# A change to a kernel

A Trainium2 kernel in raw Bass. Each change is traced through the code before it is run; then its result is given, and at the end why.

## The inputs

From the reference program:

~~~python
D_MODEL = 1024
BATCH = 1
SEQ = 256
DEPTH = 1
HEAD_DIM = 64
RMS_EPS = 1e-6
NEG_INF = -1e30
ATTN_SCALE = HEAD_DIM ** -0.5
POOL_WIDTH = 512
POOL_GROUPS = 4
POOL_GROUP_DIM = POOL_WIDTH // POOL_GROUPS
POOL_WINDOWS = (2, 4, 8, 16)
SWA_Q_HEADS = 8
SWA_KV_HEADS = 2
SWA_GROUP = SWA_Q_HEADS // SWA_KV_HEADS
SWA_WINDOW = 128
SWA_BLOCK = 128
SWA_WIDTH = SWA_Q_HEADS * HEAD_DIM
SWA_KV_WIDTH = SWA_KV_HEADS * HEAD_DIM
MOBA_HEADS = 8
MOBA_BLOCK = 256
MOBA_TOPK = 3
MOBA_Q_CHUNK = 64
MOBA_WIDTH = MOBA_HEADS * HEAD_DIM
N_BRANCH = 3
IN_SIZES = (POOL_WIDTH, POOL_WIDTH,
            SWA_WIDTH, SWA_KV_WIDTH, SWA_KV_WIDTH, SWA_WIDTH,
            MOBA_WIDTH, MOBA_WIDTH, MOBA_WIDTH, MOBA_WIDTH,
            N_BRANCH * D_MODEL)
IN_WIDTH = sum(IN_SIZES)
N_FOX_HEADS = 8
N_SB_HEADS = 8
FOX_WIDTH = N_FOX_HEADS * HEAD_DIM
SB_WIDTH = N_SB_HEADS * HEAD_DIM
N_GROUPS = 4
EXPERTS_PER_GROUP = 4
N_EXPERTS = N_GROUPS * EXPERTS_PER_GROUP
TOP_K_EXPERTS = 2
N_MOD = 6
def setup_inputs(seed=0):
    out = dict(first_inputs(seed))
    for name, value in second_inputs(seed + 1).items():
        if name != "x":
            out[name + "_2"] = value
    return out
def setup_inputs(seed=0):
    import zlib
    import numpy as np
    out = dict(_drawn_inputs(seed))
    spreads = {}
    factors = {'sink_logits': 8.0,
     'ada_b_2': 3.33,
     'norm1_g_2': 8.0,
     'b_forget_2': 8.0,
     'norm2_g_2': 5.529,
     'router_group_b_2': 8.0,
     'router_expert_b_2': 8.0,
     'final_g_2': 2.802}
    for name, (base, spread) in spreads.items():
        noise = np.random.default_rng([zlib.crc32(name.encode()), seed]).standard_normal(out[name].shape)
        drawn = base * np.exp(spread * noise) if base else spread * noise
        out[name] = jnp.asarray(drawn.astype(out[name].dtype))
    for name, factor in factors.items():
        out[name] = (out[name] * factor).astype(out[name].dtype)
    return out
~~~

## The kernel

This version passes the check below. Parts that the changes do not touch are left out, as marked.

~~~python
from contextlib import ExitStack
import numpy as np
import concourse.bass as bass
from concourse import mybir
F32 = mybir.dt.float32
F32R = mybir.dt.float32r
I32 = mybir.dt.int32
ALU = mybir.AluOpType
ACT = mybir.ActivationFunctionType
X = mybir.AxisListType.X
LN_EXP, SILU_SET = "natural_log_exp_and_others", "silu_and_others"
P = 128
T = 256
TT = T // P
D = 1024
KD = D // P
HD = 64
W512 = 512
EPS = 1e-6
NEG = -1e30
N_MOD = 6
N_EXPERTS = 16
# ... lines 23 to 25 left out
SLOTS = 64
PAIRS = N_EXPERTS // 2
WINDOWS = (2, 4, 8, 16)
CHUNK = KD * W512
RING = 5
DOUBLED = 4
SPLIT = 4
# ... lines 33 to 291 left out
    places, before = [], {}
# ... lines 293 to 303 left out
    for m, (place, first_use) in enumerate(places):
# ... lines 305 to 339 left out
STEPS, CHUNKS = plan()
# ... lines 341 to 350 left out
def last_reader(chunk, first=False):
    if chunk[0] == "ada":
        at = max(i for i, s in enumerate(STEPS) if chunk in chunk_of(s))
# ... lines 354 to 365 left out
    return slots, loads, uses, sorted((at, s, held[s]) for s, at in enumerate(free))
SLOTS_OF_CHUNKS, LOADS_OF_SLOT, DENSE_LOADS, SLOTS_LEFT = place_chunks()
# ... lines 368 to 376 left out
NORMS = [s[1:] for s in STEPS if s[0] == "norm"]
# ... lines 378 to 380 left out
def two_block_kernel(nc, a, out):
# ... lines 382 to 386 left out
    with ExitStack() as ctx:
        def sb(name, shape, dt=F32):
            return ctx.enter_context(nc.sbuf_tensor(name, shape, dt))
        def sem(name):
            return ctx.enter_context(nc.semaphore(name))
        rounded = {}
        def two_names(name, shape):
            at = -(-nc.sbuf_base // 32) * 32
# ... lines 395 to 397 left out
        shared = dict(hT=[P, KD, T], work=[P, 6656], mixed=[P, 3, 4, T],
                      gates=[P, 24, T], fa_w=[P, KD, 8], fa_hi=[P, KD, 8], x_res=[P, TT, D],
                      sig=[P, 2, W512], fox_pick=[104, 8])
        ring = [two_names(f"ring{i}", [P, CHUNK]) for i in range(RING + 2)]
        hT, work, mixed, gates, fa_w, fa_hi, x_res, sig, fox_pick = (two_names(n, shape) for n, shape in shared.items())
        as_rounded = lambda ap: bass.AP(rounded[ap.tensor.name], ap.offset, ap.ap)
        was_rounded = lambda ap: as_rounded(ap).bitcast(F32)
        con = sb("con", [P, N_CON])
        vec = sb("vec", [P, N_VEC])
        gate_rows = sb("gate_rows", [P, 2, D])
        spare = sb("spare", [P, W512])
        attn = sb("attn", [P, 4, 384])
        score = attn[:, 0:2, :]
        probT = attn[:, 2:4, :]
# ... lines 412 to 417 stand in the diff
        aff = sb("aff", [P, 2, KD])
        pw = sb("pw", [P, 4, P])
        pick = sb("pick", [P, 20])
        rbias = sb("rbias", [P, 20])
        rt_w = sb("rt_w", [P, KD, 20])
# ... lines 423 to 434 left out
        tmp = attn[:, :, :].rearrange("p b n -> p (b n)")[:, D:D + W512]
# ... lines 436 to 453 left out
        actT = work[:, 3584:4096].rearrange("p (k s) -> p k s", k=4)
        y_pair = work[:, 4096:5120]
        y_high_pair = x_res[:, 1, :]
        slotT = [work[:, at:at + T] for at in (5120, 6136)]
# ... lines 458 to 463 left out
        fin2_g = gate_rows[:, 0, :]
        out_rows = work[:, 0:2048].rearrange("p (t d) -> p t d", t=TT)
        psum = ctx.enter_context(nc.psum_tensor("psum", [P, 8, W512], F32))
        bank = [psum[:, i, :] for i in range(8)]
# ... lines 468 to 473 stand in the diff
        def unit_bank_of(n):
            return unit_bank[n % 3] if n < n_late else bank[4 + (n - UNITS.index(("rank",))) % 4]
# ... lines 476 to 484 left out
        fin2_loaded = sem("fin2_loaded")
# ... lines 486 to 490 left out
        chunk_loaded = [sem(f"chunk_loaded{s}") for s in range(RING + 2)]
        odd_loaded = [sem(f"odd_loaded{j}") for j in range(DOUBLED)]
# ... lines 493 to 535 left out
        group_shifted = sem("group_shifted")
# ... lines 537 to 540 left out
        act_chain = sem("act_chain")
        onehot_ready = sem("onehot_ready")
# ... lines 543 to 548 stand in the diff
        combine_ready = sem("combine_ready")
        actT_done = sem("actT_done")
# ... lines 551 to 553 left out
        y_high_ready = sem("y_high_ready")
        down_done = sem("down_done")
        gated_ready = sem("gated_ready")
        gated_left = sem("gated_left")
# ... lines 558 to 564 stand in the diff
        means_ready = sem("means_ready")
        guesses_ready = sem("guesses_ready")
        scales_ready = sem("scales_ready")
        weighted = sem("weighted")
        residual_done = sem("residual_done")
        xn_lo_ready = sem("xn_lo_ready")
        left_ready = sem("left_ready")
        right_ready = sem("right_ready")
        stored = sem("stored")
# ... lines 574 to 578 left out
        def wait_chunk(eng, c):
            n = CHUNKS.index(c)
            eng.wait_ge(chunk_loaded[SLOTS_OF_CHUNKS[n][0]], 16 * LOADS_OF_SLOT[n])
            return slot(c)
        def wait_chunk_used(eng, c):
            if c[0] == "ada":
                eng.wait_ge(ada_done, ADA_ORDER.index((c[1], ADA_TILES - 1)) + 1)
            else:
                eng.wait_ge(unit_done, last_reader(c))
# ... lines 588 to 592 left out
        def dense_uses(s):
            return DENSE_LOADS[s] if s < RING else 0
        slot_of = lambda j: SLOTS_LEFT[j][1] if j < RING else j
        def high(c):
            return ring[RING + (SPLITS.index(c) + 1) % 2][:, :]
# ... lines 598 to 600 left out
            return high(c)[:, piece_of(c, q)]
        PAIR_LOADS = (("expert_w_gate_2", 0), ("expert_w_up_2", 0), ("expert_w_gate_2", 1),
# ... lines 603 to 614 stand in the diff
                if k < part.shape[1]:
                    return part[:, k, :]
                k -= part.shape[1]
        def pair_sem(j, odd):
            return odd_loaded[j] if odd and j < DOUBLED else chunk_loaded[slot_of(j)]
        def pair_loaded(eng, j, it, half, odd):
            if j >= DOUBLED:
                eng.wait_ge(pair_sem(j, odd), it * 16 + 16 * (dense_uses(slot_of(j)) + 1))
            elif odd:
# ... lines 624 to 630 stand in the diff
                sp.dma_start(x_res[:, t, :], x_in[t * P:(t + 1) * P, :]).then_inc(x_loaded[t], 16)
            def load_small():
                sp.dma_start(con[:, P:N_CON], a["con"][:, P:N_CON]).then_inc(con_loaded, 16)
                with nc.allow_non_contiguous_dma(reason="few bytes"):
                    sp.dma_start(pw[:, :, :], a["pool_w"][0].rearrange("g c d -> c g d")).then_inc(small_loaded, 16)
                    sp.dma_start(fa_w[:, :, :].rearrange("p k n -> p (k n)"), a["fa_w"]).then_inc(small_loaded, 16)
                    sp.dma_start(rt_w[:, :, :].rearrange("p k n -> p (k n)"), a["router_w"]).then_inc(small_loaded, 16)
            assert CHUNKS[0] == FIRST
            first = slot(FIRST).rearrange("p (k n) -> p k n", n=W512)
            for q in pieces(FIRST):
                rows = slice(q * KD // SPLIT, (q + 1) * KD // SPLIT)
                sp.dma_start(first[:, rows, :], chunk_source(FIRST)[:, rows, :]).then_inc(first_loaded[q], 16)
            for n, c in enumerate(CHUNKS):
                if n == 0:
                    continue
                if n == 3:
                    sp.dma_start(c_rows, a["c_rows"]).then_inc(c_loaded, 16)
                if n == RING:
                    load_small()
                at, held = SLOTS_OF_CHUNKS[n]
                if held:
                    wait_chunk_used(sp, held)
                src = chunk_source(c)
                dst = slot(c)[:, 0:src.shape[1] * src.shape[2]]
                sp.dma_start(dst.rearrange("p (k n) -> p k n", n=src.shape[2]), src)\
                  .then_inc(chunk_loaded[at], 16)
            def load_part(source, j, odd, i):
# ... lines 658 to 681 stand in the diff
                        ahead = 1 if which == downs else 2
                        load_some(r * PAIRS + pair + ahead, pair + ahead, (odd + ahead) % 2, which)
                for pair in range(2):
                    step(pair, pair, (gates_0, gates_1, downs))
                with sp.Fori(1, PAIRS // 2 - 1) as two_pairs:
# ... lines 687 to 689 left out
            def after(*u):
                sp.wait_ge(unit_done, UNITS.index(u) + 1)
            def slot_left(j):
                wait_chunk_used(sp, SLOTS_LEFT[j][2])
# ... lines 694 to 697 left out
            sp.wait_ge(scores_masked, 32)
# ... lines 699 to 702 left out
            sp.wait_ge(*evicted(("proj", "s", 1, 1)))
# ... lines 704 to 718 left out
            sp.wait_ge(xn_ready, len(XN_NORMS))
            load_first(1, 3, (2,))
            sp.dma_start(fin2_g, a["fin2"]).then_inc(fin2_loaded, 16)
            load_rest_of_round(0)
            sp.wait_ge(rounds_ready, 1)
# ... lines 724 to 732 stand in the diff
            sp.wait_ge(stored, 16 * 2 * TT)
        @block.tensor
        def _(pe):
            def product(out, a, b, start, stop):
                nc.tensor.matmul(out, a[0], b[0], start=start, stop=False, skip_group_check=True)
                nc.tensor.matmul(out, a[0], b[1], start=False, stop=False, skip_group_check=True)
# ... lines 739 to 741 left out
            def parts(c, width):
# ... lines 743 to 954 left out
            def residual(n):
                t, half = n // 2, n % 2
                return nc.tensor.matmul(out_bank[n], ident, x_res[:, t, half * W512:(half + 1) * W512], start=True, stop=True,
                                        skip_group_check=True)
# ... lines 959 to 1000 left out
            def scatter_part(odd, t, half, y):
                cols = slice(half * W512, (half + 1) * W512)
                return nc.tensor.matmul(out_bank[2 * t + half], as_rounded(slotT[odd][:, t * P:(t + 1) * P]),
                                        as_rounded(y[:, cols]), start=False, stop=True, skip_group_check=True)
# ... lines 1005 to 1013 left out
            def gather_part(b, q, low):
                for k in (2 * q, 2 * q + 1):
                    for t in range(TT):
                        x = xn_low[t] if low else xn_high[:, t, :]
                        last = nc.tensor.matmul(b[:, k % 2 * T:(k % 2 + 1) * T], as_rounded(x[:, k * P:(k + 1) * P]),
                                                as_rounded(onehot[:, t].rearrange("p e s -> p (e s)")),
                                                start=not low and k == 2 * q and t == 0, stop=low and t == TT - 1,
                                                skip_group_check=True)
# ... lines 1022 to 1034 left out
            def gate_up(it, group, odd, e):
                pair_loaded(pe, 2 * e, it, group, odd)
                pair_loaded(pe, 2 * e + 1, it, group, odd)
                for k in range(KD):
                    if e == 0 and k % 2 == 0:
                        pe.wait_ge(xg_ready[k // 2], group + 1)
                    for half in range(2):
                        last = nc.tensor.matmul(gu_bank[e][HD * half:HD * half + HD, :],
# ... lines 1043 to 1048 stand in the diff
                pe.wait_ge(act_ready, it * 2 + 2)
                for k in range(4):
                    last = nc.tensor.transpose(gu_bank[1][:, k * P:(k + 1) * P], act[:, k * P:(k + 1) * P], ident)
                last.then_inc(actT_done, 1)
            def down_part(b, at, odd, e, half, k):
                return nc.tensor.matmul(b[HD * at:HD * at + HD, :], actT[:, k, e * SLOTS:(e + 1) * SLOTS],
                                        pair_rows(4 + e, odd, k)[:, half * W512:(half + 1) * W512],
                                        start=k == 0, stop=k == 3, skip_group_check=True)
            def down(it, group, odd, e):
# ... lines 1058 to 1061 left out
                last.then_inc(down_done, 1)
# ... lines 1063 to 1071 left out
            def odd_pair(it, group):
                pe.wait_ge(gated_ready, it * 2 - 1)
# ... lines 1074 to 1076 left out
                pe.wait_ge(gated_ready, it * 2)
                gate_up(it, group, 1, 1)
                pe.wait_ge(y_ready, it * 2)
# ... lines 1080 to 1094 left out
            def even_pair(it, group):
                pe.wait_ge(gated_ready, it * 2 - 1)
                gate_up(it, group, 0, 0)
                pe.wait_ge(gated_ready, it * 2)
                gate_up(it, group, 0, 1)
                pe.wait_ge(y_ready, it * 2)
# ... lines 1101 to 1109 left out
            def last_pair(it, group, r):
                pe.wait_ge(gated_ready, it * 2 - 1)
                gate_up(it, group, 1, 0)
                pe.wait_ge(gated_ready, it * 2)
                gate_up(it, group, 1, 1)
                pe.wait_ge(y_ready, it * 2)
# ... lines 1116 to 1121 left out
                pair_loaded(pe, 4, it, group, 1)
                pair_loaded(pe, 5, it, group, 1)
# ... lines 1124 to 1149 stand in the diff
            with pe.Fori(0, rounds) as r:
                it, group = r * PAIRS, r * N_GROUPS
# ... lines 1152 to 1161 left out
        def _(act_e):
            links = [0]
            def link(ins):
                links[0] += 1
                ins.then_inc(act_chain, 1)
                act_e.wait_ge(act_chain, links[0])
# ... lines 1168 to 1173 left out
            def norm_half(n, t):
# ... lines 1175 to 1177 left out
                nc.scalar.activation(junk[:, 0:W512], x_res[:, t, 0:W512], ACT.Square,
                                     accum_out=stat[:, NORMS.index((n, t)), 6:7]).then_inc(half_sumsq_ready, 1)
                if n == 1:
                    act_e.wait_ge(weighted_ready, 2 * t + 1)
                    nc.scalar.activation(junk[:, W512:D], xn[:, t, 0:W512], ACT.Square,
                                         accum_out=stat[:, NORMS.index((2, t)), 6:7]).then_inc(half_sumsq_ready, 1)
            def norm(n, t):
# ... lines 1185 to 1195 left out
                at = W512 if n == 2 else 0
# ... lines 1197 to 1324 left out
            def xn_scaled(n, t):
                act_e.wait_ge(rstd_ready, t + 1)
                nc.scalar.activation(as_rounded(xn_high[:, t, :]), x_res[:, t, :], ACT.Identity,
                                     scale=stat[:, NORMS.index((n, t)), 7:8]).then_inc(xn_ready, 1)
# ... lines 1329 to 1340 left out
            for s in STEPS:
# ... lines 1342 to 1360 left out
                elif s[0] == "route":
                    act_e.wait_ge(group_shifted, 1)
                    nc.scalar.activation(rt[:, 100:140], rt[:, 100:140], ACT.Exp).then_inc(group_exp, 1)
            def xg_phase(group, q, b):
                act_e.wait_ge(gather_done, group * 4 + q + 1)
                for k in (2 * q, 2 * q + 1):
                    last = nc.scalar.activation(xg[:, k, :], b[:, k % 2 * T:(k % 2 + 1) * T], ACT.Identity,
                                                scale=aff[:, 1, k:k + 1], bias=mod[:, 6 + k // 4, k % 4:k % 4 + 1])
                last.then_inc(xg_ready[q], 1)
            def gated_silu(it):
                nc.scalar.preload_act_table_set(SILU_SET)
                for e in range(2):
                    act_e.wait_ge(gu_done, it * 2 + e + 1)
                    nc.scalar.activation(sil[e], gu_bank[e][0:HD, :], ACT.Silu).then_inc(silu_done, 1)
# ... lines 1375 to 1384 stand in the diff
                    xg_phase(group + 1, 0, x_bank[1])
                    xg_phase(group + 1, 2, x_bank[1])
                nc.scalar.preload_act_table_set(LN_EXP)
                act_e.wait_ge(scatter_done, it + 1)
                act_e.wait_ge(gated_ready, it * 2 + 1)
                act_e.wait_ge(gated_left, it + 1)
# ... lines 1391 to 1411 stand in the diff
                it, group = r * PAIRS, r * N_GROUPS
                for q in range(3):
                    xg_phase(group, q, FIRST_BANKS[q])
                pair_of(it, group, 0)
                with act_e.Fori(0, N_GROUPS - 1) as g:
# ... lines 1417 to 1426 stand in the diff
            links[0] += 1
            act_e.wait_ge(second_squared, 2)
# ... lines 1429 to 1440 stand in the diff
                if s[0] == "split" and not low_on_dve(*s[1:]):
# ... lines 1442 to 1444 left out
                    nc.gpsimd.tensor_tensor(as_rounded(w[:, piece]), w[:, piece], was_rounded(high_piece(c, q)), ALU.subtract)\
                      .then_inc(chunk_split_pool, 1)
        @block.vector
        def _(dve):
            v = nc.vector
            links = [0]
            def link(ins):
                links[0] += 1
                ins.then_inc(dve_chain, 1)
                dve.wait_ge(dve_chain, links[0])
# ... lines 1455 to 1459 left out
            def ada(c, j):
                tile = wait_chunk(dve, ("ada", c))[:, j * D:(j + 1) * D]
# ... lines 1462 to 1478 left out
            def weighted_half(t, half):
                cols = slice(half * W512, (half + 1) * W512)
# ... lines 1481 to 1514 left out
            def x1(t):
# ... lines 1516 to 1519 left out
                for half in range(2):
                    cols = slice(half * W512, (half + 1) * W512)
                    v.scalar_tensor_tensor(x_res[:, t, cols], x_res[:, t, cols], one[:, 7:8], fin_g[:, cols], ALU.mult, ALU.mult)\
                     .then_inc(x1_ready, 1)
            def scale(n, t):
# ... lines 1525 to 1542 left out
            def unit(n, u):
# ... lines 1544 to 1547 left out
                flat = lambda ap: ap.rearrange("p n t -> p (n t)")
# ... lines 1549 to 1557 left out
                if kind == "hT" and u[1] == 0:
                    _, _, t, half = u
                    rows, cols = slice(4 * half, 4 * half + 4), slice(t * P, (t + 1) * P)
# ... lines 1561 to 1590 left out
                elif kind == "proj":
                    _, br, t, half = u
                    place = dict(c=2, b=1, a=0, f=0, s=1)
                    at = lambda br: gate_tm[:, place[br], t, half * W512:(half + 1) * W512]
                    dve.wait_ge(gates_ready, sigmoids(8 * place[br], 1 if br in "abc" else 2))
# ... lines 1596 to 1616 left out
                elif kind == "pick":
# ... lines 1618 to 1623 left out
                    v.scalar_tensor_tensor(rt[:, 32 + 4 * t:36 + 4 * t], b[:, 0:4], rstd, rbias[:, 0:4], ALU.mult, ALU.add)
                    last = v.scalar_tensor_tensor(rt[:, 40 + 16 * t:56 + 16 * t], b[:, 4:20], rstd, rbias[:, 4:20], ALU.mult, ALU.add)
                elif kind == "rank":
                    pos = rt[:, 300:340].rearrange("p (t e) -> p t e", t=TT)
# ... lines 1628 to 1634 stand in the diff
                dve.wait_ge(*evicted(("fm", "ax", 1)))
                src = pool_x
                for i, w in enumerate(WINDOWS):
# ... lines 1638 to 1654 left out
            def y_split_low(br):
                dve.wait_ge(y_hi, Y_SPLITS.index(br) + 1)
                v.tensor_tensor(as_rounded(y_low[br]), y_low[br], was_rounded(y_high[br]), ALU.subtract).then_inc(y_split_done, 1)
            def fa_split():
                dve.wait_ge(fa_hi_ready, 1)
                v.tensor_tensor(as_rounded(fa_w[:, :, :]), fa_w[:, :, :], was_rounded(fa_hi[:, :, :]), ALU.subtract).then_inc(fa_split_done, 1)
            def mods(i):
# ... lines 1662 to 1664 left out
                v.scalar_tensor_tensor(aff[:, i, :], mod[:, c:c + 2, :].rearrange("p c j -> p (c j)"), 1.0, g,
                                       ALU.add, ALU.mult).then_inc(mods_ready, 1)
# ... lines 1667 to 1681 left out
            def probs(p):
# ... lines 1683 to 1685 left out
                pair = (2 * p, 2 * p + 1)
# ... lines 1687 to 1727 left out
            def logf():
# ... lines 1729 to 1741 left out
                v.tensor_copy(as_rounded(fox_split[HD + 32:HD + 40]), was_rounded(low_at)).then_inc(fox_split_done, 1)
# ... lines 1743 to 1758 left out
            def xn_lo(t):
# ... lines 1760 to 1764 left out
                v.scalar_tensor_tensor(as_rounded(xn_low[t]), x_res[:, t, :], stat[:, i, 7:8], was_rounded(xn_high[:, t, :]),
                                       ALU.mult, ALU.subtract).then_inc(xn_lo_ready, 1)
            def route():
                dve.wait_ge(*evicted(("pick", 1)))
                fours = TT + TT * 4
# ... lines 1770 to 1778 stand in the diff
                top = rt[:, 200:208]
                two = rt[:, 210:242].rearrange("p (n e) -> p n e", e=4)
                v.tensor_scalar(top, rt[:, 150:158], 0.5, None, ALU.is_lt)
# ... lines 1782 to 1787 stand in the diff
                gd, ed = shifted[:, 0:TT], shifted[:, TT:fours]
                top = rt[:, 200:208]
                two = rt[:, 210:242].rearrange("p (n e) -> p n e", e=4)
                dve.wait_ge(group_exp, 1)
                gsum, esum, f = rt[:, 250:252], rt[:, 254:262], rt[:, 264:272]
                v.tensor_reduce(gsum, gd, X, ALU.add)
                link(v.tensor_tensor(ed, ed, two, ALU.mult))
                link(v.tensor_reduce(esum, ed, X, ALU.add))
                v.reciprocal(gsum, gsum)
                link(v.reciprocal(f, esum))
                link(v.tensor_tensor(f, f, top, ALU.mult))
                link(v.tensor_tensor(f.rearrange("p (t g) -> p t g", t=TT), f.rearrange("p (t g) -> p t g", t=TT),
                                     gsum.unsqueeze(2).to_broadcast([P, TT, 4]), ALU.mult))
                comb = rt[:, 720:760].rearrange("p (t e) -> p t e", t=TT)
                for t in range(TT):
                    last = v.tensor_tensor(comb[:, t, 0:16].rearrange("p (g e) -> p g e", e=4), ed[:, 4 * t:4 * t + 4, :],
                                           f[:, 4 * t:4 * t + 4].unsqueeze(2).to_broadcast([P, 4, 4]), ALU.mult)
                link(last)
                link(v.tensor_copy(comb[:, :, 16:20], comb[:, :, 0:4]))
# ... lines 1807 to 1812 stand in the diff
                v.tensor_copy(n_rounds[:, :], rt[:, 348:349]).then_inc(rounds_ready, 1)
            pos = rt[:, 300:340].rearrange("p (t e) -> p t e", t=TT)
            comb = rt[:, 720:760].rearrange("p (t e) -> p t e", t=TT)
            iota = cs("iota").unsqueeze(1).unsqueeze(1).to_broadcast([P, TT, 4, SLOTS])
# ... lines 1817 to 1837 left out
            def slots_turned(it, odd):
# ... lines 1839 to 1842 left out
                v.tensor_scalar(as_rounded(slotT[odd]), turned, 0.0, None, ALU.not_equal).then_inc(slotT_ready, 1)
                dve.wait_ge(slotT_ready, it + 1)
            def next_group(group, it, two_pairs):
                dve.wait_ge(gather_done, group * 4 + 4)
                dve.wait_ge(combine_ready, it + 1)
                v.tensor_tensor(as_rounded(onehot), iota, columns(pos, two_pairs + 1, 4), ALU.is_equal).then_inc(onehot_ready, 1)
                dve.wait_ge(onehot_ready, group + 2)
            def gated_act(it):
                for e in range(2):
                    dve.wait_ge(silu_done, it * 2 + e + 1)
                    v.scalar_tensor_tensor(act[e * SLOTS:(e + 1) * SLOTS, :], sil[e], weight[HD:P, e:e + 1],
# ... lines 1854 to 1864 stand in the diff
                combined(it + 1, two_pairs * 2 + odd + 1, 1 - odd)
                gated_act(it)
# ... lines 1867 to 1869 left out
                for e in range(2):
                    dve.wait_ge(down_done, it * 2 + e + 1)
                    rows = slice(e * SLOTS, (e + 1) * SLOTS)
                    left = v.tensor_tensor(y_pair[rows, 0:W512], gu_bank[e][0:HD, :], gate_rows[0:HD, 1, 0:W512], ALU.mult)
                    if e == 1:
                        left.then_inc(gated_left, 1)
                    v.tensor_tensor(y_pair[rows, W512:D], gu_bank[e][HD:P, :], gate_rows[HD:P, 1, W512:D], ALU.mult)\
                     .then_inc(gated_ready, 1)
                    if odd and e == 0:
                        xg_phase(group + 1, 3, x_bank[0])
                for half in range(2):
                    y_low_half(it, half)
            def last_pair(it, group, r):
                next_group(group, it, N_GROUPS - 1)
# ... lines 1884 to 1896 stand in the diff
            rounds = dve.value_load(n_rounds[0:1, 0:1], min_val=1, max_val=T // SLOTS)
            with dve.Fori(0, rounds) as r:
                it, group = r * PAIRS, r * N_GROUPS
                slots_turned(it, 0)
                xg_phase(group, 3, FIRST_BANKS[3])
                pair_of(it, group, 0, 0)
                with dve.Fori(0, N_GROUPS - 1) as g:
# ... lines 1904 to 1923 stand in the diff
            v.tensor_tensor(scales, guesses, newton, ALU.mult).then_inc(scales_ready, 1)
            dve.wait_ge(scales_ready, 1)
            for t in range(TT):
                v.scalar_tensor_tensor(out_rows[:, t, W512:D], out_bank[2 * t + 1], scales[:, t:t + 1], fin2_g[:, W512:D],
# ... lines 1928 to 1935 left out
def chunk_weights(inp, c):
# ... lines 1937 to 1940 left out
    elif c[0] == "wout":
        w, at = inp[("w_out", "w_out_2")[c[1] - 1]], c[2] * W512
    elif c[0] == "bkv":
        return inp["w_in"][0][:, IN1["bkv"]:IN1["bkv"] + 256]
    elif c[0] in ("bq", "bz"):
        w = inp["w_in"][0][:, IN1[c[0]]:IN1[c[0]] + W512]
        return w.reshape(D, 2, 4, HD).transpose(0, 2, 1, 3).reshape(D, W512)
    elif c[0] in IN1 or c[0] in IN2:
        w, at = (inp["w_in"], IN1[c[0]]) if c[0] in IN1 else (inp["w_in_2"], IN2[c[0]])
    else:
        w, at = ((inp["w_in"], IN1["gate"]) if c[0][0] == "g" else (inp["w_in_2"], IN2["gate"]))
# ... lines 1952 to 1985 left out
~~~

## The check

Each version is built for the chip and then run in the instruction-level simulator with its race detector on. The run must end, and the outputs must be finite and agree with the reference within bounds. A version can fail by a data race, a semaphore race, a deadlock, NaN or inf, wrong values, a read of memory that it has not written, or a refusal by the build. The simulator fills memory that was never written with NaN and refuses most reads of bytes that still belong to an earlier tile.

## Change 1, to the kernel above

~~~diff
--- before.py
+++ after.py
@@ -412,6 +412,7 @@
         stat = sb("stat", [P, 10, 9])
         first_squares, squares = stat[:, 8, 0:2], stat[:, 8, 2:4]
         half_means, logs = stat[:, 8, 4:6], stat[:, 8, 6:8]
+        second_squares = stat[:, 7, 0:2]
         guesses, newton, scales, means = (stat[:, 9, at:at + 2] for at in (0, 2, 4, 6))
         hstat = sb("hstat", [P, 2, 12])
         mod = sb("mod", [P, 2 * N_MOD, 4])
@@ -468,6 +469,7 @@
         unit_bank, o_bank, score_bank, trans_bank = bank[0:3], bank[3], bank[4:6], bank[6:8]
         out_bank = bank[0:4]
         gu_bank, x_bank = bank[4:6], bank[6:8]
+        piece_bank = (bank[4], bank[5], bank[7])
         FIRST_BANKS = (bank[4], bank[7], bank[5], bank[7])
         norm_rows = psum[:, 4:6, :].rearrange("p h n -> p (h n)")
         n_late = UNITS.index(("wout", 2, 1, 0))
@@ -543,6 +545,7 @@
         pos_moved = sem("pos_moved")
         gather_done = sem("gather_done")
         xg_ready = [sem(f"xg_ready{q}") for q in range(4)]
+        gu_half = sem("gu_half")
         gu_done = sem("gu_done")
         silu_done = sem("silu_done")
         act_ready = sem("act_ready")
@@ -558,7 +561,7 @@
         y_ready = sem("y_ready")
         scatter_done = sem("scatter_done")
         part_done = [sem(f"part_done{t}") for t in range(TT)]
-        half_down = sem("half_down")
+        piece_down = sem("piece_down")
         first_squared = sem("first_squared")
         second_squared = sem("second_squared")
         half_means_ready = sem("half_means_ready")
@@ -603,12 +606,16 @@
                       ("expert_w_up_2", 1), ("expert_w_down_2", 0), ("expert_w_down_2", 1))
         def flat(ap):
             return ap.rearrange("p k t -> p (k t)")
-        odd_places = ([ring[RING + 1][:, :]], [flat(gates[:, 8:16, :]), flat(gates[:, 16:24, :])],
+        odd_places = ([ring[RING + 1][:, 0:CHUNK // 2], ring[RING + 1][:, CHUNK // 2:CHUNK]], [flat(gates[:, 8:16, :]), flat(gates[:, 16:24, :])],
                       [flat(hT[:, :, :]), mixed[:, 0:2].rearrange("p b k t -> p (b k t)")],
                       [flat(mixed[:, 2]), con[:, CON["mask_causal"].start:CON["mask_causal"].start + 2 * W512],
                        junk, spare[:, :], pw[:, :, :].rearrange("p g n -> p (g n)")])
         def pair_parts(j, odd):
-            places = odd_places[j] if odd and j < DOUBLED else [ring[slot_of(j)][:, :]]
+            whole = ring[slot_of(j)]
+            if j >= DOUBLED:
+                places = [whole[:, :]]
+            else:
+                places = odd_places[j] if odd else [whole[:, 0:CHUNK // 2], whole[:, CHUNK // 2:CHUNK]]
             return [c.rearrange("p (k n) -> p k n", n=W512 if j < 4 else D) for c in places]
         def pair_rows(j, odd, k):
             for part in pair_parts(j, odd):
@@ -624,7 +631,7 @@
                 n = 16 * len(odd_places[j])
                 eng.wait_ge(pair_sem(j, odd), half * n + n)
             else:
-                eng.wait_ge(pair_sem(j, odd), half * 16 + 16 * (dense_uses(slot_of(j)) + 1))
+                eng.wait_ge(pair_sem(j, odd), half * 32 + 16 * (dense_uses(slot_of(j)) + 2))
         @block.sync
         def _(sp):
             for t in range(TT):
@@ -658,24 +665,35 @@
                 places = pair_parts(j, odd)
                 at = sum(place.shape[1] for place in places[:i])
                 sp.dma_start(places[i], source[:, at:at + places[i].shape[1]]).then_inc(pair_sem(j, odd), 16)
-            def load(it, pair, odd, j):
-                if j < DOUBLED:
-                    sp.wait_ge(gu_done, it * 2 - 3 + j // 2)
-                else:
-                    sp.wait_ge(down_done, it * 2 - 1 + j - DOUBLED)
+            def expert_weights(pair, j):
                 name, e = PAIR_LOADS[j]
-                w = a[name][bass.ds(pair * 2 + e, 1)].rearrange("e p (k n) -> p (e k) n", n=W512 if j < 4 else D)
-                for i in range(len(pair_parts(j, odd))):
-                    load_part(w, j, odd, i)
+                return a[name][bass.ds(pair * 2 + e, 1)].rearrange("e p (k n) -> p (e k) n", n=W512 if j < 4 else D)
+            def load_down(it, pair, odd, j):
+                sp.wait_ge(down_done, it * 2 - 1 + j - DOUBLED)
+                load_part(expert_weights(pair, j), j, odd, 0)
+            def load_half(it, pair, odd, j, half):
+                sp.wait_ge((gu_half, gu_done)[half], it * 2 - 3 + j // 2)
+                at = 0
+                for i, place in enumerate(pair_parts(j, odd)):
+                    if at // (KD // 2) == half:
+                        load_part(expert_weights(pair, j), j, odd, i)
+                    at += place.shape[1]
             def load_first(odd, j, parts=(0,)):
+                if j < DOUBLED and not (odd and j):
+                    parts = (0, 1)
                 name, e = PAIR_LOADS[j]
                 w = a[name][2 * odd + e].rearrange("p (k n) -> p k n", n=W512 if j < 4 else D)
                 for i in parts:
                     load_part(w, j, odd, i)
             gates_0, gates_1, downs = (0, 1), (2, 3), (4, 5)
             def load_some(it, pair, odd, which):
-                for j in which:
-                    load(it, pair, odd, j)
+                if which == downs:
+                    for j in which:
+                        load_down(it, pair, odd, j)
+                else:
+                    for half in range(2):
+                        for j in which:
+                            load_half(it, pair, odd, j, half)
             def load_rest_of_round(r):
                 def step(pair, odd, order):
                     for which in order:
@@ -724,9 +742,13 @@
             rounds = sp.value_load(n_rounds[0:1, 0:1], min_val=1, max_val=T // SLOTS)
             with sp.If(rounds > 1):
                 with sp.Fori(1, rounds) as r:
-                    load_some(r * PAIRS, 0, 0, gates_0 + gates_1 + downs)
-                    load_some(r * PAIRS + 1, 1, 1, gates_0 + gates_1)
+                    for which in (gates_0, gates_1, downs):
+                        load_some(r * PAIRS, 0, 0, which)
+                    for which in (gates_0, gates_1):
+                        load_some(r * PAIRS + 1, 1, 1, which)
                     load_rest_of_round(r)
+            sp.wait_ge(left_ready, 1)
+            sp.dma_start(out[0][0:P, 0:W512], out_rows[:, 0, 0:W512]).then_inc(stored, 16)
             for t in range(TT):
                 sp.wait_ge(right_ready, t + 1)
                 sp.dma_start(out[0][t * P:(t + 1) * P, W512:D], out_rows[:, t, W512:D]).then_inc(stored, 16)
@@ -1043,6 +1065,8 @@
                                                 xg[:, k, (2 * odd + e) * SLOTS:(2 * odd + e + 1) * SLOTS],
                                                 pair_rows(2 * e + half, odd, k),
                                                 start=k == 0, stop=k == KD - 1, skip_group_check=True)
+                    if k == KD // 2 - 1:
+                        last.then_inc(gu_half, 1)
                 last.then_inc(gu_done, 1)
             def turn_act(it):
                 pe.wait_ge(act_ready, it * 2 + 1)
@@ -1124,26 +1148,35 @@
                 for k in range(4):
                     for e in range(2):
                         last = down_part(gu_bank[0], e, 1, e, 0, k)
-                last.then_inc(half_down, 1)
-                for k in range(4):
-                    for e in range(2):
-                        last = down_part(gu_bank[1], e, 1, e, 1, k)
-                        if k == 3:
-                            last.then_inc(down_done, 1)
-                    if k == 1:
+                last.then_inc(piece_down, 1)
+                def scatter_piece(c):
+                    cols = slice(W512 + (c - 1) * T, W512 + c * T)
+                    pe.wait_ge(gated_ready, it * 2 + c)
+                    for t in range(TT):
+                        if c == 2:
+                            pe.wait_ge(first_squared, r * (2 * TT) + TT + t + 1)
+                        nc.tensor.matmul(out_bank[2 * t + 1][:, (c - 1) * T:c * T], was_rounded(slotT[1][:, t * P:(t + 1) * P]), y_pair[:, cols],
+                                         start=False, stop=True, skip_group_check=True).then_inc(part_done[t], 1)
+                for c in (1, 2):
+                    for k in range(4):
+                        for e in range(2):
+                            at = W512 + (c - 1) * T
+                            last = nc.tensor.matmul(piece_bank[c][HD * e:HD * e + HD, 0:T], actT[:, k, e * SLOTS:(e + 1) * SLOTS],
+                                                    pair_rows(4 + e, 1, k)[:, at:at + T],
+                                                    start=k == 0, stop=k == 3, skip_group_check=True)
+                            if k == 3 and c == 2:
+                                last.then_inc(down_done, 1)
+                        if (c, k) == (2, 1):
+                            scatter_piece(1)
+                    if c == 1:
+                        last.then_inc(piece_down, 1)
                         pe.wait_ge(y_high_ready, it * 2 + 1)
                         for t in range(TT):
                             scatter_part(1, t, 0, y_high_pair)
-                    if k == 2:
                         pe.wait_ge(y_ready, it * 2 + 1)
                         for t in range(TT):
                             scatter_part(1, t, 0, y_pair).then_inc(part_done[t], 1)
-                pe.wait_ge(y_high_ready, it * 2 + 2)
-                for t in range(TT):
-                    scatter_part(1, t, 1, y_high_pair)
-                pe.wait_ge(y_ready, it * 2 + 2)
-                for t in range(TT):
-                    scatter_part(1, t, 1, y_pair).then_inc(part_done[t], 1)
+                scatter_piece(2)
             first_gathers(0)
             pe.wait_ge(rounds_ready, 1)
             rounds = pe.value_load(n_rounds[0:1, 0:1], min_val=1, max_val=T // SLOTS)
@@ -1375,10 +1408,10 @@
                 act_e.wait_ge(actT_done, it + 1)
                 nc.scalar.activation(actT.rearrange("p k s -> p (k s)"), gu_bank[1], ACT.Copy)\
                   .then_inc(actT_evicted, 1)
-            def y_high_half(half):
+            def y_high_half(half, n=1):
                 cols = slice(half * W512, (half + 1) * W512)
                 nc.scalar.activation(as_rounded(y_high_pair[:, cols]), y_pair[:, cols], ACT.Copy)\
-                  .then_inc(y_high_ready, 1)
+                  .then_inc(y_high_ready, n)
             def pair_of(it, group, odd):
                 gated_silu(it)
                 if odd:
@@ -1391,21 +1424,25 @@
                 y_high_half(0)
                 act_e.wait_ge(gated_ready, it * 2 + 2)
                 y_high_half(1)
-            def squares_of(t, half, sums):
-                return nc.scalar.activation((act, tmp)[t], out_bank[2 * t + half], ACT.Square, scale=D ** -0.5,
+            def squares_of(t, c, sums):
+                b = out_bank[2 * t] if c == 0 else out_bank[2 * t + 1][:, (c - 1) * T:c * T]
+                return nc.scalar.activation((act, tmp)[t][:, 0:b.shape[1]], b, ACT.Square, scale=D ** -0.5,
                                             accum_out=sums[:, t:t + 1])
             def last_pair(it, r):
                 gated_silu(it)
                 nc.scalar.preload_act_table_set(LN_EXP)
                 act_e.wait_ge(scatter_done, it + 1)
                 act_e.wait_ge(gated_left, it + 1)
-                y_high_half(0)
-                for t in range(TT):
-                    act_e.wait_ge(part_done[t], r * 2 + 1)
-                    squares_of(t, 0, first_squares).then_inc(first_squared, 1)
-                act_e.wait_ge(gated_ready, it * 2 + 2)
-                y_high_half(1)
-                act_e.wait_ge(first_squared, (r + 1) * TT)
+                y_high_half(0, 2)
+                for c, sums in enumerate((first_squares, second_squares)):
+                    for t in range(TT):
+                        act_e.wait_ge(part_done[t], r * 3 + c + 1)
+                        if c:
+                            act_e.wait_ge(first_squared, r * (2 * TT) + t + 1)
+                        elif t:
+                            act_e.wait_ge(weighted, r * TT + 1)
+                        squares_of(t, c, sums).then_inc(first_squared, 1)
+                act_e.wait_ge(first_squared, (r + 1) * (2 * TT))
             act_e.wait_ge(rounds_ready, 1)
             rounds = act_e.value_load(n_rounds[0:1, 0:1], min_val=1, max_val=T // SLOTS)
             with act_e.Fori(0, rounds) as r:
@@ -1417,10 +1454,9 @@
                     pair_of(it + g * 2 + 1, group + g, 1)
                     pair_of(it + g * 2 + 2, group + g + 1, 0)
                 last_pair(it + PAIRS - 1, r)
-            act_e.wait_ge(part_done[0], rounds * 2)
-            squares_of(0, 1, squares).then_inc(second_squared, 1)
-            act_e.wait_ge(part_done[1], rounds * 2)
-            squares_of(1, 1, squares).then_inc(second_squared, 1)
+            for t in range(TT):
+                act_e.wait_ge(part_done[t], rounds * 3)
+                squares_of(t, 2, squares).then_inc(second_squared, 1)
             act_e.wait_ge(half_means_ready, 1)
             act_e.wait_ge(second_squared, 1)
             nc.scalar.activation(logs[:, 0:1], squares[:, 0:1], ACT.Ln, bias=half_means[:, 0:1]).then_inc(act_chain, 1)
@@ -1429,12 +1465,12 @@
             link(nc.scalar.activation(logs[:, 1:2], squares[:, 1:2], ACT.Ln, bias=half_means[:, 1:2]))
             nc.scalar.activation(guesses, logs, ACT.Exp, scale=-0.5).then_inc(guesses_ready, 1)
             act_e.wait_ge(scales_ready, 1)
+            act_e.wait_ge(weighted, rounds * TT)
             for t in range(TT):
-                act_e.wait_ge(weighted, t + 1)
                 left = out_rows[:, t, 0:W512]
                 nc.scalar.activation(left, left, ACT.Copy, scale=scales[:, t:t + 1]).then_inc(left_ready, 1)
-                act_e.wait_ge(left_ready, t + 1)
-                act_e.dma_start(out[0][t * P:(t + 1) * P, 0:W512], left).then_inc(stored, 16)
+            act_e.wait_ge(left_ready, TT)
+            act_e.dma_start(out[0][P:TT * P, 0:W512], out_rows[:, 1, 0:W512]).then_inc(stored, 16)
         @block.gpsimd
         def _(pool_e):
             for s in STEPS:
@@ -1628,7 +1664,6 @@
                     sel = rt[:, 0:32].rearrange("p (t e) -> p t e", t=TT)
                     link(v.scalar_tensor_tensor(pos[:, :, 0:16], b[:, 0:32].rearrange("p (t e) -> p t e", t=TT), 1.0,
                                                 sel, ALU.add, ALU.mult))
-                    v.tensor_scalar(pos[:, :, 16:20], pos[:, :, 0:4], -float(SLOTS), None, ALU.add)
                     last = v.tensor_reduce(rt[:, 340:341], b[:, 32:48], X, ALU.max)
                 last.then_inc(dve_evicted, 1)
             def pool():
@@ -1770,9 +1805,6 @@
                 logits = rt[:, 32:72].rearrange("p (n e) -> p n e", e=4)
                 shifted = rt[:, 100:140].rearrange("p (n e) -> p n e", e=4)
                 most = rt[:, 80:90]
-                link(v.tensor_reduce(most, logits, X, ALU.max))
-                v.tensor_tensor(shifted, logits, most.unsqueeze(2).to_broadcast([P, fours, 4]), ALU.subtract)\
-                 .then_inc(group_shifted, 1)
                 rank = rt[:, 150:190].rearrange("p (n e) -> p n e", e=4)
                 ranks(rank, logits, fours, 400)
                 erank = rank[:, TT:fours]
@@ -1782,6 +1814,9 @@
                 link(v.tensor_scalar(two, erank, 1.5, None, ALU.is_lt))
                 sel = rt[:, 0:32].rearrange("p (n e) -> p n e", e=4)
                 v.tensor_tensor(sel, two, top.unsqueeze(2).to_broadcast([P, 8, 4]), ALU.mult).then_inc(sel_ready, 1)
+                link(v.tensor_reduce(most, logits, X, ALU.max))
+                v.tensor_tensor(shifted, logits, most.unsqueeze(2).to_broadcast([P, fours, 4]), ALU.subtract)\
+                 .then_inc(group_shifted, 1)
             def weigh():
                 fours = TT + TT * 4
                 shifted = rt[:, 100:140].rearrange("p (n e) -> p n e", e=4)
@@ -1807,6 +1842,7 @@
             def slots():
                 dve.wait_ge(*evicted(("rank",)))
                 v.tensor_tensor(as_rounded(onehot), iota, columns(pos, 0, 4), ALU.is_equal).then_inc(onehot_ready, 1)
+                v.tensor_scalar(pos[:, :, 16:20], pos[:, :, 0:4], -float(SLOTS), None, ALU.add).then_inc(pos_moved, 1)
                 ends = cs("round_ends")
                 link(v.scalar_tensor_tensor(rt[:, 344:348], ends, rt[:, 340:341], ones[:, 0:4], ALU.is_lt, ALU.mult,
                                             accum_out=rt[:, 348:349]))
@@ -1854,11 +1890,11 @@
                                            gu_bank[e][HD:P, :], ALU.mult, ALU.mult).then_inc(act_ready, 1)
                 dve.wait_ge(scatter_done, it + 1)
                 dve.wait_ge(act_ready, it * 2 + 2)
-            def y_low_half(it, half):
+            def y_low_half(it, half, n=1):
                 cols = slice(half * W512, (half + 1) * W512)
                 dve.wait_ge(y_high_ready, it * 2 + half + 1)
                 v.tensor_tensor(as_rounded(y_pair[:, cols]), y_pair[:, cols], was_rounded(y_high_pair[:, cols]), ALU.subtract)\
-                 .then_inc(y_ready, 1)
+                 .then_inc(y_ready, n)
             def pair_of(it, group, two_pairs, odd):
                 if odd:
                     next_group(group, it, two_pairs)
@@ -1884,13 +1920,27 @@
                 combined(it + 1, PAIRS, 0)
                 v.tensor_scalar(pos, pos, -float(SLOTS), None, ALU.add).then_inc(pos_moved, 1)
                 gated_act(it)
-                dve.wait_ge(half_down, r + 1)
+                dve.wait_ge(piece_down, r * 2 + 1)
                 v.tensor_tensor(y_pair[:, 0:W512], gu_bank[0], gate_rows[:, 1, 0:W512], ALU.mult).then_inc(gated_left, 1)
-                y_low_half(it, 0)
-                dve.wait_ge(down_done, it * 2 + 2)
-                v.tensor_tensor(y_pair[:, W512:D], gu_bank[1], gate_rows[:, 1, W512:D], ALU.mult).then_inc(gated_ready, 2)
-                y_low_half(it, 1)
-                dve.wait_ge(pos_moved, r + 1)
+                y_low_half(it, 0, 2)
+                gate_piece(1, r)
+                weigh(1, r)
+                dve.wait_ge(first_squared, r * (2 * TT) + 1)
+                weigh(0, r)
+                gate_piece(2, r)
+                dve.wait_ge(pos_moved, r + 2)
+            def gate_piece(c, r):
+                cols = slice(W512 + (c - 1) * T, W512 + c * T)
+                if c == 1:
+                    dve.wait_ge(piece_down, r * 2 + 2)
+                else:
+                    dve.wait_ge(down_done, (r + 1) * (2 * PAIRS))
+                v.tensor_tensor(y_pair[:, cols], piece_bank[c][:, 0:T], gate_rows[:, 1, cols], ALU.mult)\
+                 .then_inc(gated_ready, 1)
+            def weigh(t, r):
+                dve.wait_ge(part_done[t], r * 3 + 1)
+                dve.wait_ge(fin2_loaded, 16)
+                v.tensor_tensor(out_rows[:, t, 0:W512], out_bank[2 * t], fin2_g[:, 0:W512], ALU.mult).then_inc(weighted, 1)
             dve.wait_ge(onehot_ready, 1)
             combined(0, 0, 0, True)
             dve.wait_ge(rounds_ready, 1)
@@ -1904,20 +1954,16 @@
                     pair_of(it + g * 2 + 1, group + g, g, 1)
                     pair_of(it + g * 2 + 2, group + g + 1, g + 1, 0)
                 last_pair(it + PAIRS - 1, group + N_GROUPS - 1, r)
-            def weigh_left(t):
-                v.tensor_tensor(out_rows[:, t, 0:W512], out_bank[2 * t], fin2_g[:, 0:W512], ALU.mult).then_inc(weighted, 1)
-            dve.wait_ge(first_squared, rounds * TT)
-            v.tensor_scalar(half_means, first_squares, EPS, None, ALU.add).then_inc(half_means_ready, 1)
-            dve.wait_ge(fin2_loaded, 16)
-            weigh_left(0)
-            weigh_left(1)
+            dve.wait_ge(first_squared, rounds * (2 * TT))
+            link(v.tensor_scalar(half_means, first_squares, EPS, None, ALU.add))
+            v.tensor_tensor(half_means, half_means, second_squares, ALU.add).then_inc(half_means_ready, 1)
             dve.wait_ge(half_means_ready, 1)
             dve.wait_ge(second_squared, 2)
             v.tensor_tensor(means, squares, half_means, ALU.add).then_inc(means_ready, 1)
             dve.wait_ge(guesses_ready, 1)
             dve.wait_ge(means_ready, 1)
             for t in range(TT):
-                dve.wait_ge(part_done[t], rounds * 2)
+                dve.wait_ge(part_done[t], rounds * 3)
             link(v.tensor_tensor(newton, guesses, guesses, ALU.mult))
             link(v.tensor_tensor(newton, newton, means, ALU.mult))
             link(v.tensor_scalar(newton, newton, -0.5, 1.5, ALU.mult, ALU.add))
~~~

### Trace

1. Hunks in order.
 - `second_squares = stat[:, 7, 0:2]`; `piece_bank = (bank[4], bank[5], bank[7])`.
 - New semaphore `gu_half`; `half_down` becomes `piece_down`.
 - `odd_places[0]` and the even places for j<4 are split into halves; the even wait becomes `half * 32 + 16 * (dense_uses + 2)`.
 - SP: `load_down`, `load_half`, new `parts` in `load_first`, and the left store of rows 0:128.
 - PE: `gu_half` increment; the last pair's right half goes as two 256-column pieces through banks 5 and 7, with `scatter_piece`.
 - ACT: `y_high_half(0, 2)`, squares in three pieces, one store.
 - DVE: `pos[:, :, 16:20]` moves to `slots`, `group_shifted` moves later, and `gate_piece` and `weigh(t, r)` enter each round, replacing `weigh_left`.

2. Do the halves and their counts agree? An even j has two 4-row places and two DMAs, so 32 per load. Group 0 needs 16·dense+32, as written; group 1 needs 32 more. Odd j=0 has len 2, so n=32, and `load_first` with odd=1, j=0 takes `(0, 1)`. Odd j=3 has places of 2, 2, 2, 1 and 1 rows (junk taken as the remaining two rows of eight), with `at` 0, 2, 4, 6, 7. The first two fall in half 0 and the rest in half 1. Every part is issued once. The hidden `load_first` calls for odd j=1..3 keep their parts.

3. May a half be overwritten too early? `load_half` waits for `it * 2 - 3 + j // 2`. For it=2 and j=0 that is `gu_half>=1`, the k=3 matmul of pair 0, e=0. Rows 0..3 have been read by then, since the Trainium skill (TensorE page) states that MATMULs complete in program order. For it=9 and j=2 it is 16: pair 7, e=1. Could the new DMA's increments meet the old `pair_loaded` wait? PE passes both waits at the head of `gate_up`, before that `gu_half` increment. Closed.

4. Last pair on PE, r=0, it=7. `gated_ready` stands at 14 after seven pairs. The bank 4 product increments `piece_down` to 1, piece 1 in bank 5 raises it to 2. Bank 5 held the act transposes, but the down products read `actT`, which is copied out of that bank. Their actT wait lies in left-out lines, used by the bank 4 product first. Who last read bank 7? PE waits `y_ready>=15` before the first bank 7 matmul. That increment follows all earlier DVE work, and it depends on ACT's `y_high_ready`, so older readers of both engines are finished.

5. Can this order deadlock? DVE gates bank 4 after `piece_down>=1`. ACT makes y_high (+2, to 16) and DVE makes y_low (+2, to 16). PE scatters the left half, `part_done[t]`=1. DVE's `gate_piece(1)` needs `piece_down>=2`, already given, and sets `gated_ready`=15. PE does k=0,1 of piece 2, then `scatter_piece(1)` makes `part_done`=2. PE finishes k=2,3 without a wait and `down_done` reaches 16, equal to `(r+1)*16`. `weigh(1)` needs `part_done[1]>=1`; `weigh(0)` needs `first_squared>=1` from ACT's t=0 square, which waits only for `part_done[0]>=1`. ACT's t=1 square needs `weighted>=1`, from `weigh(1)`. `gate_piece(2)` sets 16. `scatter_piece(2)` needs `first_squared` 3 and 4, which need `part_done>=2` and `first_squared` 1 and 2 from the two squares above. No cycle.

6. PSUM bank pairs. ACT reads bank 0 while DVE reads bank 2; they swap only after `weighted>=1` and `first_squared>=1`. ACT reads bank 1 for c=1 while PE writes bank 3. PE's c=2 write to bank 1 waits for count 3 and to bank 3 for count 4, matching `r*4+TT+t+1`. DVE reads bank 5 while PE writes bank 7. The final right-half DVE reads of banks 1 and 3 follow `guesses_ready`, after both `second_squared` reads. No pair is left open.

7. Round r=1: `part_done` waits are 4, 5 and 6, with three increments per round; `first_squared` 5..8; `piece_down` 3 and 4; `weighted` 3. The end waits are `rounds*3`, `rounds*(2*TT)` and `rounds*TT`. All agree. Next-round scatters into banks 0 and 2 need new `y_high_ready` and `y_ready`, issued after these reads.

8. Is the `scatter_piece` operand legal? `was_rounded(slotT[1])` is an F32 view and `y_pair[:, cols]` is written as F32 by `gate_piece`, so both operands are fp32 and no unrounded F32R is read. `start=False` adds onto the residual group. The piece matmuls for e=0 and e=1 start at partitions 0 and 64, in separate quadrants, so their `start` flags do not clear each other.

9. `weigh(t, r)` now writes `work[:, 0:512]` and `work[:, 1024:1536]` inside each round. Does a next-round input live there? The placement of `xg`, `xn_high` and `xn_low` is left out. If it is `xg`, gate/up reads of the round are over, since the writes follow `part_done`. A next-round `xg_phase` write follows a gather, queued behind `scatter_piece(2)`, which waits on `gated_ready` from `gate_piece(2)`, issued after `weigh(0)`. DVE is a strict FIFO by the skill's PSUM page. If `xn_high` lay there, later rounds would be wrong; the printed lines do not settle this.

10. The name `weigh` already exists in the vector block. Does the old zero-argument call meet the new function? The new `def` runs after `last_pair`; from there the printed code goes straight to `dve.wait_ge(onehot_ready, 1)` and `combined(...)`. The routing steps must have run earlier, since `slots` produces that increment. The old binding serves them. `last_pair` resolves the new one when called in the loop.

11. `pos[:, :, 16:20]` is written in `slots` after `evicted(("rank",))`; its first printed reader is `next_group(..., N_GROUPS - 1)`, long after the `link` that follows. `pos_moved` reaches 1, then r+2 per round, as the new wait says. In `route`, `ranks` reads `logits`, not `shifted`; ACT's Exp still waits `group_shifted`.

12. Tail. `first_squares` plus EPS is linked, then `second_squares` is added and `half_means_ready` raised; ACT adds piece 2 through the bias, so all 1024 columns count. Reused `act` and `tmp` are ordered by the `first_squared` waits. Row 7 of `stat` at columns 0:2 would at worst hold dead norm sums. `stored` gets 16+32 from SP and 16 from ACT, equal to 64. The ACT store waits `left_ready>=2`, SP's waits 1, and `left` waits `rounds*TT`.

13. Weighing: no counted wait fails and no bank pair is open. The riskiest new access is the in-round write of `out_rows` into `work`; its ordering closes by `gated_ready`, while its placement rests on left-out lines. Second is the bank 7 piece, closed by `pe.wait_ge(y_ready, it * 2 + 1)`. The forecast is that the version passes.

Verdict before the run: it passes the check (chance of passing: 79 in 100).

### Result

The version passed the check. It also gave the right result on a Trainium2 chip.

## Why change 1 passed

A near version read memory that it had not written, or went out of bounds:

~~~text
RuntimeError: Attempt to read data for sbuf tensor work (id: 22) accessed memory that's potentially conflicting with
  - work_rounded_57 (line 396, 
~~~

From that version to this one:

~~~diff
--- before.py
+++ after.py
@@ -1156,5 +1156,5 @@
                         if c == 2:
                             pe.wait_ge(first_squared, r * (2 * TT) + TT + t + 1)
-                        nc.tensor.matmul(out_bank[2 * t + 1][:, (c - 1) * T:c * T], slotT[1][:, t * P:(t + 1) * P], y_pair[:, cols],
+                        nc.tensor.matmul(out_bank[2 * t + 1][:, (c - 1) * T:c * T], was_rounded(slotT[1][:, t * P:(t + 1) * P]), y_pair[:, cols],
                                          start=False, stop=True, skip_group_check=True).then_inc(part_done[t], 1)
                 for c in (1, 2):
~~~

The easiest break is the new fp32 scatter in `scatter_piece`. It reads its stationary operand from bytes of `work` that `slots_turned` writes under the other name, `as_rounded(slotT[odd])`. `was_rounded` is `as_rounded(ap).bitcast(F32)`: it addresses the rounded tensor's name and only reinterprets the dtype, so the reader and the writer use one name, and the matmul still takes both operands as fp32. The moving operand, `y_pair[:, cols]`, is written under the plain name by `gate_piece`, so its plain read is right too.

The near version differs in that one operand: `slotT[1][:, t * P:(t + 1) * P]`. Its message says a read of sbuf tensor `work` met memory "potentially conflicting with" `work_rounded_57`. The message shows no instruction, but this is the only changed line, so the reader is very likely this matmul. The rule comes from that message: the simulator keys bytes to the tensor name that last wrote them. The dtype is not what decides, since both forms are F32. The address is the same under either name, so harm on a chip is unlikely for the near version; not run.

The order also holds. `pe.wait_ge(gated_ready, it * 2 + c)` covers `y_pair`, and the `first_squared` wait keeps piece 2 out of a bank that ScalarE is reading.

The trace in hindsight. The forecast was right. Step 8 came nearest: it calls `was_rounded(slotT[1])` "an F32 view" and names `gate_piece` as writer of `y_pair`, but never says that the view keeps the rounded tensor's name, nor that `slots_turned` wrote the bytes under it. That is what the near run turns on. Steps 4 to 7 recount correctly: `gated_ready` 14, 15, 16; `part_done` 4 to 6 in round 1. Step 9 (placement of `xn_high` and `xg`), step 10 (where the old `weigh` is called), step 12 (row 7 of `stat`) and part of step 2 (the size of `junk`) rested on left-out lines. The pass settles steps 10 and 12 for the checked inputs; step 9 only for the rounds those inputs ran.

To carry over. When a new matmul reads bytes of a buffer that has two names, find the instruction that last wrote them and check that the read goes through the same name, as `was_rounded` does here; a matching dtype and address do not satisfy this simulator.
